# A change to a kernel

A Trainium2 kernel in raw Bass. Each change is traced through the code before it is run; then its result is given, and at the end why.

## The inputs

From the reference program:

~~~python
D_MODEL = 1024
BATCH = 1
SEQ = 256
DEPTH = 1
CHUNK = 64
Q_BLOCK = 2 * CHUNK
SB_HEADS = 8
SB_HEAD_DIM = 64
SB_WIDTH = SB_HEADS * SB_HEAD_DIM
SSM_GROUP = 16
SSM_WIDTH = 512
SSM_GROUPS = SSM_WIDTH // SSM_GROUP
SSM_STATE = 64
PLE_DIM = 256
N_EXPERTS = 32
TOP_K = 4
D_FF = D_MODEL
SWIGLU_LIMIT = 7.0
SWIGLU_ALPHA = 1.702
MOE_BLOCK = 256
EPS = 1e-6
IN_COLS = 3 * SB_WIDTH + SSM_WIDTH + 2 * D_MODEL
kernel_name = "hybrid_stickbreak_s5_moe_ple"
_drawn_inputs = setup_inputs
def setup_inputs(seed: int = 0) -> dict:
    key = jax.random.key(seed)
    ks = iter(jax.random.split(key, 40))
    f32 = jnp.float32
    L = DEPTH
    def nrm(shape, scale):
        return jax.random.normal(next(ks), shape, f32) * scale
    def gain(shape):
        return 1.0 + 0.05 * jax.random.normal(next(ks), shape, f32)
    n_idx = jnp.arange(SSM_STATE, dtype=f32)
    return {
        "x": nrm((BATCH, SEQ, D_MODEL), 1.0),
        "p": nrm((DEPTH, BATCH, SEQ, PLE_DIM), 1.0),
        "g_mix": gain((L, D_MODEL)),
        "w_in": nrm((L, D_MODEL, IN_COLS), D_MODEL ** -0.5),
        "g_q": gain((L, SB_HEAD_DIM)),
        "g_k": gain((L, SB_HEAD_DIM)),
        "w_attn_branch": nrm((L, SB_WIDTH, D_MODEL), SB_WIDTH ** -0.5),
        "a_re": -0.5 + nrm((L, SSM_GROUPS, SSM_STATE), 0.01),
        "a_im": math.pi * n_idx + nrm((L, SSM_GROUPS, SSM_STATE), 0.01),
        "log_dt": jax.random.uniform(next(ks), (L, SSM_GROUPS), f32,
                                     math.log(1e-3), math.log(1e-1)),
        "b_re": nrm((L, SSM_GROUPS, SSM_STATE, SSM_GROUP), (2 * SSM_GROUP) ** -0.5),
        "b_im": nrm((L, SSM_GROUPS, SSM_STATE, SSM_GROUP), (2 * SSM_GROUP) ** -0.5),
        "c_re": nrm((L, SSM_GROUPS, SSM_GROUP, SSM_STATE), (2 * SSM_STATE) ** -0.5),
        "c_im": nrm((L, SSM_GROUPS, SSM_GROUP, SSM_STATE), (2 * SSM_STATE) ** -0.5),
        "d_skip": gain((L, SSM_WIDTH)),
        "w_glu": nrm((L, SSM_WIDTH, 2 * D_MODEL), SSM_WIDTH ** -0.5),
        "b_glu": nrm((L, 2 * D_MODEL), 0.01),
        "w_out": nrm((L, D_MODEL, D_MODEL), D_MODEL ** -0.5),
        "g_ffn": gain((L, D_MODEL)),
        "w_router": nrm((L, D_MODEL, N_EXPERTS), D_MODEL ** -0.5),
        "b_router": nrm((L, N_EXPERTS), 0.01),
        "w_up": nrm((L, N_EXPERTS, D_MODEL, 2 * D_FF), D_MODEL ** -0.5),
        "b_up": nrm((L, N_EXPERTS, 2 * D_FF), 0.01),
        "w_down": nrm((L, N_EXPERTS, D_FF, D_MODEL), D_FF ** -0.5),
        "b_down": nrm((L, N_EXPERTS, D_MODEL), 0.01),
        "g_ple_gate": gain((L, D_MODEL)),
        "w_ple_gate": nrm((L, D_MODEL, D_MODEL), D_MODEL ** -0.5),
        "w_ple_proj": nrm((L, PLE_DIM, D_MODEL), PLE_DIM ** -0.5),
        "g_ple_post": gain((L, D_MODEL)),
    }
def setup_inputs(seed=0):
    import zlib
    import numpy as np
    out = dict(_drawn_inputs(seed))
    spreads = {}
    factors = {'g_q': 2.717,
     'g_k': 3.195,
     'a_re': 8.0,
     'b_re': 3.043,
     'b_im': 3.704,
     'b_glu': 5.382,
     'b_up': 8.0,
     'b_down': 8.0,
     'g_ple_gate': 6.874}
    for name, (base, spread) in spreads.items():
        noise = np.random.default_rng([zlib.crc32(name.encode()), seed]).standard_normal(out[name].shape)
        drawn = base * np.exp(spread * noise) if base else spread * noise
        out[name] = __import__('jax').numpy.asarray(drawn.astype(out[name].dtype))
    for name, factor in factors.items():
        out[name] = (out[name] * factor).astype(out[name].dtype)
    return out
~~~

## The kernel

This version passes the check below. Parts that the changes do not touch are left out, as marked.

~~~python
from contextlib import ExitStack
import concourse.bass as bass
from concourse import mybir
P = 128
HALF = P // 2
BANK = 512
NBANKS = 8
F32 = mybir.dt.float32
BF16 = mybir.dt.bfloat16
I32 = mybir.dt.int32
ALU = mybir.AluOpType
ACT = mybir.ActivationFunctionType
AX = mybir.AxisListType.X
# ... lines 14 to 28 left out
class Steps:
# ... lines 30 to 36 left out
    def link(self, ins):
        self.did(ins)
        self.settle()
        return ins
# ... lines 41 to 54 stand in the diff
    _, SEQ, D = x.shape
    PLE = p.shape[3]
    G, N = a_re.shape[1:]
    GC = b_re.shape[3]
    W = G * GC
    E = w_router.shape[2]
    F = w_down.shape[2]
    DH = g_q.shape[1]
    H = w_attn.shape[1] // DH
    TB = SEQ // P
    DT = D // P
    WT = W // P
    PAIRS = H // 2
    TILES = G * N // P
    assert (TB, DT, WT, PAIRS, TILES, E, F, PLE) == (2, 8, 4, 4, 16, 32, D, 2 * P)
    BANKS = order_of_banks()
    with ExitStack() as ctx:
# ... lines 72 to 81 left out
        small = sb("small", 680)
# ... lines 83 to 85 left out
        bank = [ctx.enter_context(nc.psum_tensor(f"bank{i}", [P, BANK], F32)) for i in range(NBANKS)]
        def area(at, *dims):
            n = 1
            for d in dims:
                n *= d
            ap = ring[:, at:at + n] if at < PLACES * PLACE else arena[:, at - PLACES * PLACE:at - PLACES * PLACE + n]
            if len(dims) == 2:
                return ap.rearrange("p (a b) -> p a b", a=dims[0])
            if len(dims) == 3:
                return ap.rearrange("p (a b c) -> p a b c", a=dims[0], b=dims[1])
            return ap
        def spread(ap, n):
            return ap.unsqueeze(2).broadcast_to([ap.shape[0], ap.shape[1], n])
        A_TC, A_Q, A_K, A_QT, A_KT, A_X, A_HT, A_V, A_UT, A_OT, A_GY, A_GATE, A_BT, A_CT = (
            0, 32768, 33792, 34816, 35840, 36864, 38912, 40960, 41984, 43008, 44032, 45056, 49152, 50176)
        X = area(A_X, TB, D)
        HT = area(A_HT, DT, SEQ)
        Q = area(A_Q, TB, 512)
        K = area(A_K, TB, 512)
        QT = area(A_QT, PAIRS, SEQ)
        KT = area(A_KT, PAIRS, SEQ)
        V = area(A_V, TB, 512)
        UT = area(A_UT, WT, SEQ)
        OT = area(A_OT, PAIRS, SEQ)
        GY = area(A_GY, WT, SEQ)
        COS = area(A_TC, TILES, SEQ)
        SIN = area(A_TC + 4096, TILES, SEQ)
        GATE = area(A_GATE, 2 * DT, SEQ)
        BT = area(A_BT, 2, WT, P)
        CT = area(A_CT, 3, WT, P)
        SQ = area(A_UT, 4, 512)
        SOFT = area(A_Q, 4, 384)
        PROB = area(A_GY, 2, 384)
        ROT = area(A_X, 3, 512)
# ... lines 120 to 125 stand in the diff
        C_MASK = area(A_GATE + 2560, 2, WT, P)
        S5 = area(A_GATE + 3584, 32, TILES)
        PR = area(A_OT, P)
        LDT = area(A_OT + 128, 2)
        SZ = area(A_X, 4, SEQ)
# ... lines 131 to 134 left out
        WPP = area(A_X, PLE // P, D)
        XS = area(A_V + 512, DT, CAP)
        ACTT = area(A_V + 1024, WT, P)
# ... lines 138 to 142 left out
        ACTS = area(A_V + 2048, 3, 512)
        PIN = area(A_V + 3584, TB, PLE)
        PLEV = area(A_X, TB, D)
        GPOST = area(A_BT, D)
        PT_IN = area(A_BT + 1024, PLE // P, SEQ)
        BDOWN = area(A_BT + 1536, 512)
# ... lines 149 to 157 left out
        WR = area(R0 + 612, DT, E)
        GT = area(A_BT + 2048, TB, P)
        GATES4 = area(A_BT + 2304, TB, P)
# ... lines 161 to 169 stand in the diff
        SSQ = small[:, 112:120]
        RSTD = small[:, 120:128]
        HSQ = small[:, 128:160]
        PARITY = small[:, 160:162]
        TOP8 = small[:, 162:178]
        NTOP = small[:, 178:180]
        SUM = small[:, 180:184]
        CNT = small[:, 184:186]
        BROUT = small[:, 186:218]
        AKC = small[:, 218:234]
        AKS = small[:, 234:250]
        AKT = small[:, 576:576 + 3 * TILES]
        ODD = small[:, 282:283]
        MARK_POOL, MARK = small[:, 283:284], small[:, 285:286]
        TABLE = small[:, 284:285]
        EYES = small[:, 624:624 + E + 1]
        EYES2 = small[:, 576:576 + E]
        PSQ = small[:, 288:292]
        PRT = small[:, 286:288]
        TRI = small[:, 320:448]
        ONES = small[:, 448:576]
# ... lines 191 to 197 stand in the diff
                 "down_bias_in gain_in gate_gain_in cast_set rest_set_0 rest_set_1 up_bias_in up_bias_set post_in ple_in pp_ms pp_root "
                 "gt_full gt_set bd_full bd_add over_done x3_set x3_sq x3_ms x3_root xt3_full xt3_set pg_full "
                 "pg_sig fin_set stored dve_step act_step pool_step").split()
        S = {n: sem(n) for n in names}
# ... lines 202 to 206 left out
        TURN = {k: (EARLY[i % 6], i // 6) for i, k in enumerate(W_ORDER)}
# ... lines 208 to 210 left out
        LAST_READ = {("in", 3): "u1", ("in", 0): "q1", ("in", 1): "k1", ("in", 2): "v1", ("attn", 0): "a3",
# ... lines 212 to 236 left out
        def expert_source(e, c, n=1):
            one = slice(e, e + 1) if isinstance(e, int) else bass.ds(e, 1)
            if c < 4:
                rows, k = w_up[0, one, 4 * P * (c // 2):4 * P * (c // 2 + 1), :], 2
            else:
                rows, k = w_down[0, one, :, :], 4
            if n == 2:
                return rows.rearrange("o (p k) n -> p (o k n)", p=P)
            return rows.rearrange("o (p h k) n -> p h (o k n)", p=P, k=k)[:, c % 2, :]
        PASSES = TB * P // CAP - 1
        def wait_full(eng, job):
            eng.wait_ge(full[BANKS[job][0]], BANKS[job][1] + 1)
        def release(ins, job):
            return ins.then_inc(free[BANKS[job][0]], 1)
        def released(eng, job):
            eng.wait_ge(free[BANKS[job][0]], BANKS[job][1] + 1)
        def ps(job):
# ... lines 254 to 260 stand in the diff
            tiles = slice(lo, lo + n)
            c_a, s_a = AKC[:, tiles], AKS[:, tiles]
            c_sq, s_sq, c_s = (AKT[:, TILES * i + lo:TILES * i + lo + n] for i in range(3))
            for level in range(LEVELS):
                k = 1 << level
                if level == 0:
                    st.did(eng.memset(COS[:, tiles, 0:1], 1.0))
                    st.link(eng.memset(SIN[:, tiles, 0:1], 0.0))
                c_k, s_k = spread(c_a, k), spread(s_a, k)
                tmp = area(tmp_at, n * k).rearrange("p (a b) -> p a b", a=n)
                c0, s0, c1, s1 = COS[:, tiles, 0:k], SIN[:, tiles, 0:k], COS[:, tiles, k:2 * k], SIN[:, tiles, k:2 * k]
                st.did(eng.tensor_tensor(tmp, s0, s_k, ALU.mult))
                tt(c1, c0, c_k, ALU.mult)
                st.did(eng.tensor_tensor(s1, s0, c_k, ALU.mult))
                tt(c1, c1, tmp, ALU.subtract)
                tt(tmp, c0, s_k, ALU.mult)
                tt(s1, s1, tmp, ALU.add)
                if level < LEVELS - 1:
                    st.did(eng.tensor_tensor(c_sq, c_a, c_a, ALU.mult))
                    st.did(eng.tensor_tensor(s_sq, s_a, s_a, ALU.mult))
                    tt(c_s, c_a, s_a, ALU.mult)
                    st.did(eng.tensor_tensor(c_a, c_sq, s_sq, ALU.subtract))
                    tt(s_a, c_s, c_s, ALU.add)
        GX, UG, UU, WTB, ATB, YB = 0, 1, 2, 3, 4, 5
        SCATTER = (6, 7, WTB, ATB)
        XT3B = (GX, UG, UU, YB)
# ... lines 287 to 302 stand in the diff
                sp.dma_start(X[:, t, :], x[0, t * P:(t + 1) * P, :]).then_inc(S[f"x_in_{t}"], 16)
            def source(key):
# ... lines 305 to 312 left out
            def load(at, src):
                sp.dma_start(place(at).rearrange("p (a n) -> p a n", a=src.shape[1]), src).then_inc(arrived[at], 16)
            def load_rows(at, src, n=1):
                sp.dma_start(place(at, n), src).then_inc(arrived[at], 16)
            held = {}
            for key in W_ORDER:
                at = TURN[key][0]
                if at in held:
                    wait_full(sp, held[at])
                src = source(key)
                if key == ("in", 0):
# ... lines 324 to 329 stand in the diff
                if key == ("in", 1):
                    sp.wait_ge(S["b_zero"], 1)
                    for r, src in enumerate((b_re, b_im)):
                        for q in range(2):
                            sp.dma_start(B_RAW[q * N:(q + 1) * N, r, :, q * GC:(q + 1) * GC],
                                         src[0].rearrange("(t q) n c -> q n t c", q=2)[q]).then_inc(S["bc_in"], 16)
                    for r, src in enumerate((c_re, c_im)):
                        sp.dma_start(C_RAW[:, r, :, :],
                                     src[0].rearrange("(b g) c n -> (g c) b n", b=WT)).then_inc(S["bc_in"], 16)
            released(sp, "y3")
            for i in range(PLACES):
                at = spot(0, i)
                if at in held:
                    wait_full(sp, held[at])
                elif at == PLACES - 1:
                    wait_full(sp, "lg")
                    sp.wait_ge(S["cast_set"], 3 * TB)
                load_rows(at, expert_source(i // PER_EXPERT, i % PER_EXPERT))
            def left(n, c):
                if c < 3:
                    sp.wait_ge(READ[c + 3], n - 1)
                else:
                    sp.wait_ge(READ[c - 3], n)
# ... lines 353 to 363 left out
            for i in range(PLACES, PER_EXPERT * FIRST):
                n, c = divmod(i, PER_EXPERT)
                load_piece(n, n, c)
            with sp.Fori(0, (LAST - FIRST) // PERIOD) as g:
# ... lines 368 to 373 left out
            for c, at in enumerate(GATE_AT):
                left(E, c)
                sp.dma_start(place(at), w_ple_gate[0, 4 * P * c:4 * P * (c + 1), :].rearrange("(p k) n -> p (k n)", p=P)).then_inc(
                    arrived[at], 16)
            sp.wait_ge(S["flag_set"], 1)
            crowd = sp.value_load(flag[0:1, 0:1], min_val=0, max_val=SEQ)
            with sp.If(crowd > CAP):
                sp.wait_ge(M["y_full"], E)
                with sp.Fori(0, E) as e:
                    with sp.Fori(0, PASSES) as j:
                        n = E + e * PASSES + j
                        for c in range(PER_EXPERT):
                            sp.wait_ge(READ[c], n)
                            load_rows(OVER[c], expert_source(e, c))
            for i, (t, cols, _) in enumerate(PARTS):
                sp.wait_ge(S["fin_set"], i + 1)
                sp.dma_start(out[0, t * P:(t + 1) * P, cols], X2[:, t, cols]).then_inc(S["stored"], 16)
            sp.wait_ge(S["stored"], 16 * len(PARTS))
        @block.gpsimd
        def _(pool):
            st = Steps(pool, S["pool_step"])
            for m, v in ((ident[:, :], 0.0), (neg_ones[:, :], -1.0), (neg_tri[:, :], -1.0), (TRI, 1.0), (ONES, 1.0),
# ... lines 396 to 407 left out
            st.settle()
            pool.sem_inc(S["ident_set"], 1)
# ... lines 410 to 419 stand in the diff
                released(pool, f"x{i}")
                if b and j == 0:
                    wait_full(pool, f"y{b - 1}")
                for s, table in enumerate((COS, SIN)):
                    pool.tensor_tensor(pairs(BACK[:, j, s, :]), pairs(ROT[:, i % 3, :]),
# ... lines 425 to 428 left out
            released(pool, "y3")
            for g in range(4):
                rows = slice(E * g, E * (g + 1))
                pool.dma_start(BDOWN[rows, :], b_down[0, :, 512 * (g % 2):512 * (g % 2 + 1)]).then_inc(S["down_bias_in"], 16)
                pool.dma_start(BUP_IN[rows, :], b_up[0, :, F * (g // 2):F * (g // 2 + 1)]).then_inc(S["up_bias_in"], 16)
# ... lines 434 to 437 left out
                pool.wait_ge(S["cast_set"], 2 * i + 2)
                pool.tensor_tensor(XN[:, 0, :], XN[:, 0, :], XB[:, i, 0, :], ALU.subtract).then_inc(S["rest_set_0"], 1)
# ... lines 440 to 447 stand in the diff
            for t in range(TB):
                act.wait_ge(S[f"x_in_{t}"], 16)
                act.activation(X_SQ[:, t, :], X[:, t, :], ACT.Square, accum_out=SSQ[:, t:t + 1]).then_inc(S["x_sq"], 1)
            for t in range(TB):
                act.wait_ge(S["x_ms"], t + 1)
                act.activation(RSTD[:, t:t + 1], SSQ[:, t:t + 1], ACT.Sqrt).then_inc(S["x_root"], 1)
            for i, job in enumerate(("q0", "q1", "k0", "k1")):
# ... lines 455 to 461 stand in the diff
            act.wait_ge(S["head_ms_all"], 1)
            act.activation(HSQ, HSQ, ACT.Sqrt).then_inc(S["head_root"], 1)
            for t in range(TB):
                wait_full(act, f"v{t}")
                release(act.activation(V[:, t, :], ps(f"v{t}")[:, :], ACT.Copy), f"v{t}")
            for r in range(2):
                wait_full(act, f"bt{r}")
                release(act.activation(BT[:, r, :, :], pairs(ps(f"bt{r}")[:, :], WT), ACT.Copy),
                        f"bt{r}")
            wait_full(act, "ct0")
            act.activation(CT[:, 0, :, :], pairs(ps("ct0")[:, :], WT), ACT.Copy)
            release(act.activation(CT[:, 1, :, :], pairs(ps("ct0")[:, :], WT), ACT.Copy, scale=-1.0),
                    "ct0")
            wait_full(act, "ct1")
            release(act.activation(CT[:, 2, :, :], pairs(ps("ct1")[:, :], WT), ACT.Copy, scale=-1.0),
                    "ct1")
            def gate(i):
                wait_full(act, f"g{i}")
                release(act.activation(GATE[:, 2 * i:2 * i + 2, :], pairs(ps(f"g{i}")[:, :]), ACT.Sigmoid), f"g{i}")
            BESIDE = {0: "u0", 1: "u1", 3: "g0", 5: "g1"}
            for s in range(PAIRS + 2):
                pair = (2 * s, 2 * s + 1) if s < PAIRS else ()
# ... lines 484 to 486 left out
                for h in (2 * s - 2, 2 * s - 1) if 1 <= s <= PAIRS else ():
# ... lines 488 to 490 left out
                    release(act.activation(PROB[:, h % 2, :], ps(f"z{h}")[:, 0:384], ACT.Exp),
                            f"z{h}")
                st.settle()
                for h in pair:
                    act.activation(SOFT[:, h % 4, :], SOFT[:, h % 4, :], ACT.Ln, bias=1.0).then_inc(S["soft_set"], 1)
# ... lines 496 to 499 left out
                if beside[0] == "u":
                    wait_full(act, beside)
                    release(act.activation(UT[:, 2 * i:2 * i + 2, :], pairs(ps(beside)[:, :]), ACT.Copy), beside)
                elif i < EARLY_GATES:
                    wait_full(act, beside)
                    release(act.activation(GATE[:, 2 * i:2 * i + 2, :], pairs(ps(beside)[:, :]), ACT.Copy), beside)
                else:
                    gate(i)
            for i in range(EARLY_GATES):
                released(act, f"g{i}")
# ... lines 510 to 513 left out
            for b in range(WT):
                released(act, f"y{b}")
                act.activation(GY[:, b, :], GY[:, b, :], ACT.Gelu_apprx_tanh).then_inc(S["gelu_set"], 1)
            for i in range(DT):
                wait_full(act, f"glu{i}")
# ... lines 519 to 525 stand in the diff
            act.dma_start(WR.rearrange("p (c k) n -> p c k n", k=4),
                          w_router[0].rearrange("(c p k) n -> p c k n", p=P, k=4)).then_inc(S["router_in"], 16)
            act.dma_start(GPLE.rearrange("p (c k) -> p c k", k=4),
# ... lines 529 to 533 left out
            for g in range(4):
                rows = slice(E * g, E * (g + 1))
                act.activation(BUP[rows, :].rearrange("p (m j) -> p m j", j=4),
                               BUP_IN[rows, :].rearrange("p (m h j) -> p h m j", h=2, j=4)[:, g % 2, :, :],
                               ACT.Copy).then_inc(S["up_bias_set"], 1)
            for t in range(TB):
                for c in range(2):
                    released(act, f"out{2 * t + c}")
# ... lines 542 to 544 left out
                if t == 0:
                    wait_full(act, "pt")
                    release(act.activation(PT_IN, pairs(ps("pt")[:, :], PLE // P), ACT.Copy), "pt")
            def embeddings(c):
                for t in range(TB):
                    wait_full(act, f"pp{TB * c + t}")
                for t in range(TB):
                    job = f"pp{TB * c + t}"
                    act.activation(PLEV[:, t, 512 * c:512 * (c + 1)], ps(job)[:, :], ACT.Copy)
                    release(act.activation(ps(job)[:, :], ps(job)[:, :], ACT.Square,
# ... lines 555 to 565 left out
            for t in range(TB):
                act.activation(GATES[:, t, :], LOGIT[:, t, 0:E], ACT.Exp, bias=NTOP[:, t:t + 1]).then_inc(S["exp_set"], 1)
# ... lines 568 to 570 left out
            def expert(m, n):
# ... lines 572 to 574 left out
                act.activation(ACTT, pairs(bank[ATB][:, :], WT), ACT.Copy).then_inc(m["at_set"], 1)
# ... lines 576 to 596 left out
            for i, (t, cols, at) in enumerate(PARTS):
# ... lines 598 to 601 left out
        def _(dve):
            st = Steps(dve, S["dve_step"])
            T = lambda i: S5[:, i, :]
            def ts(*a):
                return st.link(dve.tensor_scalar(*a))
            def tt(*a):
                return st.link(dve.tensor_tensor(*a))
            def stt(*a):
# ... lines 610 to 621 stand in the diff
                mean_plus_eps(SSQ[:, t:t + 1], D).then_inc(S["x_ms"], 1)
# ... lines 623 to 634 stand in the diff
                for k in range(TAYLOR - 1, 1, -1):
                    stt(y, y, 1.0 / k, z, ALU.mult, ALU.mult)
                    ts(y, y, 1.0, None, ALU.add)
# ... lines 638 to 640 left out
            LR, LI = PAR[:, P_ARE:P_ARE + TILES], PAR[:, P_AIM:P_AIM + TILES]
            expm1(T(0), PAR[:, P_LDT:P_LDT + TILES], T(1))
# ... lines 643 to 653 left out
            dve.tensor_scalar(T(10), T(10), PI_F32, -PI_F32, ALU.min, ALU.max).then_inc(S["angle_set"], 1)
# ... lines 655 to 657 left out
            st.link(dve.tensor_copy(AKS, T(12)))
# ... lines 659 to 665 left out
            st.link(dve.reciprocal(T(8), T(8)))
# ... lines 667 to 670 left out
            tt(T(18), T(7), LR, ALU.mult)
            tt(T(19), T(6), LI, ALU.mult)
            tt(T(18), T(18), T(19), ALU.subtract)
# ... lines 674 to 682 stand in the diff
            dve.wait_ge(S["odd_set"], 1)
            odd = ODD.bitcast(I32)
            ts(odd, odd, 4, 1, ALU.logical_shift_right, ALU.bitwise_and)
            st.link(dve.tensor_copy(PARITY[:, 1:2], odd))
            ts(PARITY[:, 0:1], PARITY[:, 1:2], -1.0, 1.0, ALU.mult, ALU.add)
            for r in range(2):
                for q in range(2):
                    st.did(dve.tensor_scalar(C_MASK[:, r, :, q * N:(q + 1) * N], C_RAW[:, r, :, :],
# ... lines 691 to 696 stand in the diff
            mean_plus_eps(HSQ, DH).then_inc(S["head_ms_all"], 1)
            dve.wait_ge(S["head_root"], 1)
            st.link(dve.reciprocal(HSQ, HSQ))
            for i in range(4):
                v = (Q, K)[i // 2][:, i % 2, :].rearrange("p (h d) -> p h d", h=H)
                released(dve, f"{'qk'[i // 2]}{i % 2}")
                dve.tensor_tensor(v, v, spread(HSQ[:, H * i:H * (i + 1)], DH), ALU.mult).then_inc(S["heads_set"], 1)
            for i in range(4):
                job = f"{'qk'[i // 2]}t{i % 2}"
# ... lines 706 to 712 stand in the diff
                    wait_full(dve, f"z{h}")
                    if h >= 4:
                        dve.wait_ge(S["cum_full"], h - 3)
                    ts(SOFT[:, h % 4, :], ps(f"z{h}")[:, 0:384], 0.0, -2.0, ALU.max, ALU.mult)
                    dve.tensor_tensor(SOFT[:, h % 4, :], SOFT[:, h % 4, :], ps(f"z{h}")[:, 0:384],
                                      ALU.add).then_inc(S["abs_set"], 1)
                for h in (2 * s, 2 * s + 1) if s < PAIRS else ():
                    dve.wait_ge(S["soft_set"], h + 1)
                    dve.scalar_tensor_tensor(SOFT[:, h % 4, :], ps(f"z{h}")[:, 0:384], 0.0, SOFT[:, h % 4, :],
                                             ALU.max, ALU.add).then_inc(S["sp_set"], 1)
                if s >= 2:
                    job = f"o{s - 2}"
                    wait_full(dve, job)
# ... lines 726 to 732 stand in the diff
                    wait_full(dve, f"a{i}")
                    released(dve, f"g{i}")
# ... lines 735 to 742 stand in the diff
                wait_full(dve, job)
                if i >= 3:
                    dve.wait_ge(S["back_set"], 2 * (i - 2))
                st.did(dve.tensor_tensor(pairs(m2), pairs(m1[:, :]), SIN[:, i:i + 1, :].broadcast_to([P, 2, SEQ]), ALU.mult))
                tt(pairs(m1[:, :]), pairs(m1[:, :]), COS[:, i:i + 1, :].broadcast_to([P, 2, SEQ]), ALU.mult)
# ... lines 748 to 751 left out
                release(dve.tensor_tensor_scan(m2[:, SEQ:], decay, m1[:, SEQ:], 0.0, ALU.mult, ALU.add), job)
# ... lines 753 to 757 left out
            released(dve, "a3")
            released(dve, "g7")
            for i in range(DT):
# ... lines 761 to 767 stand in the diff
                dve.tensor_tensor(GATE[:, i, :], GATE[:, i, :], z, ALU.add).then_inc(S["mixed_set"], 1)
            dve.wait_ge(S["x_again"], 16 * TB)
            for t in range(TB):
                for c in range(2):
# ... lines 772 to 774 left out
                    release(dve.tensor_tensor(part, part, ps(job)[:, :], ALU.add), job)
# ... lines 776 to 778 left out
                st.link(dve.reciprocal(RSTD[:, 2 + t:3 + t], RSTD[:, 2 + t:3 + t]))
# ... lines 780 to 784 left out
                for half in range(2):
                    job = f"xt{2 * t + half}"
                    wait_full(dve, job)
                    release(dve.tensor_tensor(H2T[:, 4 * half:4 * half + 4, t * P:(t + 1) * P], pairs(ps(job)[:, :], 4),
                                              spread(GFFN[:, 4 * half:4 * half + 4], P), ALU.mult), job)
# ... lines 790 to 799 left out
            def select_weighted(m, e, slots):
                for t in range(TB):
                    last = dve.tensor_scalar(pairs(WSEL[:, t, :]), slots.unsqueeze(1).broadcast_to([P, 2, CAP]),
# ... lines 803 to 812 left out
            st.link(dve.tensor_copy(SLOT, SLOT_I))
# ... lines 814 to 818 left out
            release(dve.tensor_copy(LOGIT[:, :, 0:E], ps("lg")[:, 0:TB * E].rearrange("p (t e) -> p t e", t=TB)), "lg")
            released(dve, "lg")
# ... lines 821 to 835 left out
            st.did(dve.scalar_tensor_tensor(RANK[:, :, 0:E], ps("rk")[:, 0:TB * E].rearrange("p (t e) -> p t e", t=TB), 1.0,
                                            CHOSEN, ALU.add, ALU.mult))
            release(dve.tensor_reduce(CNT[0:1, 0:1], ps("rk")[0:1, TB * E:TB * E + E], AX, ALU.max), "rk")
            released(dve, "rk")
            dve.tensor_copy(flag[0:1, 0:1], CNT[0:1, 0:1]).then_inc(S["flag_set"], 1)
            st.link(dve.tensor_scalar(RANK[:, :, 0:E], RANK[:, :, 0:E], -1.0, None, ALU.add))
            def gathered(m, n):
                dve.wait_ge(m["gx_full"], n + 1)
                dve.tensor_tensor(XS, pairs(bank[GX][:, :], DT), spread(GFFN, CAP),
# ... lines 845 to 868 left out
            def add_biases():
                for i in (3, 2, 0, 1):
                    t, c = divmod(i, 2)
# ... lines 872 to 889 left out
            st.link(dve.tensor_reduce(SUM[:, 0:TB], GATES, AX, ALU.add))
            st.link(dve.reciprocal(SUM[:, 0:TB], SUM[:, 0:TB]))
            tt(GATES, GATES, spread(SUM[:, 0:TB], E), ALU.mult)
            dve.tensor_copy(GATES4.rearrange("p t (g e) -> p t g e", g=4),
                            GATES.unsqueeze(2).broadcast_to([P, TB, 4, E])).then_inc(S["gates_ready"], 1)
            for c in range(2):
                for t in range(TB):
                    released(dve, f"pp{TB * c + t}")
# ... lines 898 to 901 left out
            st.link(dve.reciprocal(PRT, PRT))
# ... lines 903 to 928 left out
            for i in range(4):
                t, half = divmod(i, 2)
                dve.wait_ge(S["xt3_full"], i + 1)
                dve.tensor_tensor(XT3[:, 4 * half:4 * half + 4, t * P:(t + 1) * P], pairs(bank[XT3B[i]][:, :], 4),
                                  spread(GPLE[:, 4 * half:4 * half + 4], P), ALU.mult).then_inc(S["xt3_set"], 1)
# ... lines 934 to 937 left out
            for i, (t, cols, _) in enumerate(PARTS):
# ... lines 939 to 942 left out
        def _(pe):
            I = ident[:, :]
            def take(job):
                at, use = BANKS[job]
                if use:
                    pe.wait_ge(free[at], use)
                return bank[at]
            def done(ins, job):
                return ins.then_inc(full[BANKS[job][0]], 1)
# ... lines 952 to 969 stand in the diff
                    m = parts[i]
                    for k in range(n):
                        last = pe.matmul(b[:, SEQ * i:SEQ * (i + 1)], weight(key, a)[:, k, P * m:P * (m + 1)], rhs[:, k, :],
                                         start=(k == 0), stop=(k == n - 1))
                if 1 in halves:
                    done(last, job)
# ... lines 976 to 984 stand in the diff
                                     start=(k == 0), stop=(k == DT - 1))
                done(last, f"{name}{t}")
            def projected(job, *halves):
                i = int(job[1])
                n = 3 if job[0] == "u" else 4 + i // 2
# ... lines 990 to 998 stand in the diff
                b = take(job)
                pe.wait_ge(S["heads_set"], i + 1)
                for k in range(PAIRS):
                    last = pe.transpose(b[:, P * k:P * (k + 1)], (Q, K)[i // 2][:, i % 2, P * k:P * (k + 1)], I)
                done(last, job)
            tokens("v", 1)
            pe.wait_ge(S["bbar_set"], 1)
            for r in range(2):
                b = take(f"bt{r}")
                flat = B_BAR[:, r, :, :].rearrange("p t c -> p (t c)")
                for k in range(WT):
                    last = pe.transpose(b[:, P * k:P * (k + 1)], flat[:, P * k:P * (k + 1)], I)
                done(last, f"bt{r}")
            for r in range(2):
                b = take(f"ct{r}")
                for k in range(WT):
                    last = pe.transpose(b[:, P * k:P * (k + 1)], C_MASK[:, r, k, :], I)
                done(last, f"ct{r}")
            def s5_in(blk):
                bs = [take(f"x{4 * blk + j}") for j in range(4)]
                for r in range(2):
                    for j in range(4):
                        rows = slice(32 * j, 32 * j + 32)
                        last = pe.matmul(bs[j][:, SEQ * r:SEQ * (r + 1)], BT[rows, r, blk, :], UT[rows, blk, :],
                                         start=True, stop=True)
                        if r == 1:
                            done(last, f"x{4 * blk + j}")
            def s5_out(blk):
                b = take(f"y{blk}")
                pe.wait_ge(S["back_set"], 8 * (blk + 1))
                for k, (c, s, r) in enumerate(((0, 0, 0), (1, 1, 1), (2, 1, 0), (2, 0, 1))):
# ... lines 1030 to 1032 left out
                done(last, f"y{blk}")
            released(pe, "kt1")
            projected("u0", 0)
            for s in range(PAIRS + 2):
                if s < PAIRS:
                    zs = [take(f"z{2 * s + q}") for q in range(2)]
                    for k, (lo, n) in enumerate(((0, SEQ), (P, P))):
                        for q in range(2):
                            rows = slice(DH * q, DH * (q + 1))
                            pe.matmul(zs[q][:, SEQ * k:SEQ * k + n], KT[rows, s, P * k:P * (k + 1)], QT[rows, s, lo:lo + n],
                                      start=(k == 0), stop=False, skip_group_check=True)
                    for q in range(2):
# ... lines 1045 to 1047 left out
                        done(last, f"z{2 * s + q}")
                if 1 <= s <= PAIRS:
                    for h in (2 * s - 2, 2 * s - 1):
                        b, sp = ps(f"z{h}"), SOFT[:, h % 4, :]
                        pe.wait_ge(S["sp_set"], h + 1)
                        pe.matmul(b[:, 0:SEQ], neg_tri[:, :], sp[:, 0:SEQ], start=False, stop=True, skip_group_check=True)
                        pe.matmul(b[:, P:SEQ], neg_ones[:, :], sp[:, SEQ:], start=False, stop=True, skip_group_check=True)
                        pe.matmul(b[:, SEQ:SEQ + P], neg_tri[:, :], sp[:, SEQ:], start=False, stop=True,
                                  skip_group_check=True).then_inc(S["cum_full"], 1)
                if s >= 2:
                    b = take(f"o{s - 2}")
                    for k in range(2):
                        for q in range(2):
                            h = 2 * (s - 2) + q
                            released(pe, f"z{h}")
                            last = pe.matmul(b[DH * q:DH * (q + 1), P * k:SEQ], V[:, k, DH * h:DH * (h + 1)],
                                             PROB[:, q, SEQ * k:SEQ * (k + 1) - P * k],
                                             start=(k == 0), stop=(k == 1))
                    done(last, f"o{s - 2}")
# ... lines 1067 to 1075 left out
                else:
                    released(pe, "ct1")
                    released(pe, "u1")
# ... lines 1079 to 1184 left out
            def up_bias(m, n):
                pe.wait_ge(m["pick_set"], n + 1)
                for w in range(2):
                    for h in range(2):
                        rows = slice(E * (2 * w + h), E * (2 * w + h + 1))
# ... lines 1190 to 1206 left out
            def down(m, n, piece_in, bias_of_next=True):
                pe.wait_ge(m["act_set"], n + 1)
                rows = ACTS[:, 1, :].rearrange("p (m j) -> p j m", j=4)
# ... lines 1210 to 1229 left out
                for q in range(4):
                    t, c = divmod(q, 2)
                    rows = slice(HALF * c, HALF * (c + 1))
# ... lines 1233 to 1265 left out
            for i in range(4):
                t, c = divmod(i, 2)
                rows = slice(E * i, E * (i + 1))
# ... lines 1269 to 1302 left out
            for t in range(TB):
                pe.wait_ge(S["x3_set"], t + 1)
                for half in range(2):
                    rows = X2[:, t, 512 * half:512 * (half + 1)].rearrange("p (m k) -> p k m", k=4)
# ... lines 1307 to 1341 left out
~~~

## The check

Each version is built for the chip and then run in the instruction-level simulator with its race detector on. The run must end, and the outputs must be finite and agree with the reference within bounds. A version can fail by a data race, a semaphore race, a deadlock, NaN or inf, wrong values, a read of memory that it has not written, or a refusal by the build. The simulator fills memory that was never written with NaN and refuses most reads of bytes that still belong to an earlier tile.

## Change 1, to the kernel above

~~~diff
--- before.py
+++ after.py
@@ -41,14 +41,15 @@
 def order_of_banks():
     def x(blk):
         return [f"x{4 * blk + j}" for j in range(4)]
-    jobs = ["par", "ht0", "ht1", "ht2", "ht3", "q0", "q1", "k0", "k1", "v0", "qt0", "qt1", "kt0", "kt1", "v1"]
+    jobs = ["ht0", "ht1", "gm", "rs0", "ht2", "ht3", "rs1", "par", "q0", "q1", "par2", "k0", "k1", "v0", "qt0", "qt1", "kt0", "kt1", "v1"]
     jobs += ["bt0", "bt1", "ct0", "ct1", "u0", "z0", "z1", "u1", "z2", "z3", "z4", "z5", "o0", "g0", "z6", "z7", "o1"]
     jobs += ["o2", "g1", "o3", *x(0), "g2", *x(1), "g3", "y0", "g4", *x(2), "g5", "y1", "g6", *x(3), "g7", "y2"]
     jobs += ["a0", "a1", "a2", "y3", "a3"]
     jobs += [f"glu{i}" for i in range(8)]
     jobs += ["out0", "out1", "out2", "xt0", "xt1", "pt", "out3", "lg", "pp0", "xt2", "xt3", "pp1", "pp2",
              "rk", "pp3"]
-    return {name: (i % NBANKS, i // NBANKS) for i, name in enumerate(jobs)}
+    lead = -len(jobs) % NBANKS
+    return {name: ((i + lead) % NBANKS, i // NBANKS) for i, name in enumerate(jobs)}
 def hybrid_layer(nc, x, p, g_mix, w_in, g_q, g_k, w_attn, a_re, a_im, log_dt, b_re, b_im, c_re, c_im, d_skip,
                  w_glu, b_glu, w_out, g_ffn, w_router, b_router, w_up, b_up, w_down, b_down,
                  g_ple_gate, w_ple_gate, w_ple_proj, g_ple_post, out):
@@ -120,6 +121,9 @@
         BACK = area(A_Q, 4, 2, 512)
         X_SQ = area(A_TC, TB, D)
         DIAG = area(A_GY, TB, P)
+        GM = area(A_GY + 256, P)
+        PR2 = area(A_GY + 384, P)
+        ROOTS = area(A_GY + 512, TB, P)
         B_RAW = area(A_GATE, 2, TILES, 2 * GC)
         B_BAR = area(A_GATE + 1024, 2, TILES, 2 * GC)
         C_RAW = area(A_GATE + 2048, 2, WT, N)
@@ -161,9 +165,11 @@
         X3_SQ = area(A_GATE, TB, D)
         SELB = area(R0 + 868, CAP).bitcast(BF16).rearrange("p (t c) -> p t c", t=TB)
         PICK = area(R0 + 932, CAP)
-        NPAR = 78
-        PAR = small[:, 0:NPAR]
-        P_ARE, P_AIM, P_LDT, P_GMIX, P_DSKIP, P_BGLU, P_GQ, P_GK = 0, 16, 32, 48, 56, 60, 76, 77
+        NPAR, NPAR2 = 48, 22
+        PAR, PAR2 = small[:, 0:NPAR], small[:, NPAR:NPAR + NPAR2]
+        P_ARE, P_AIM, P_LDT = 0, 16, 32
+        P_DSKIP, P_BGLU, P_GQ, P_GK = 0, 4, 20, 21
+        GMIX = small[:, 70:70 + DT]
         RHO = small[:, 96:112]
         GFFN = small[:, 658:658 + DT]
         GPLE = small[:, 666:666 + DT]
@@ -191,7 +197,7 @@
         full = [sem(f"full{i}") for i in range(NBANKS)]
         free = [sem(f"free{i}") for i in range(NBANKS)]
         arrived = [sem(f"arrived{i}") for i in range(PLACES)]
-        names = ("x_in_0 x_in_1 half_in params_in dt_in bc_in ident_set odd_set b_zero x_sq x_ms x_root x_normal dt_rows angle_set "
+        names = ("x_in_0 x_in_1 half_in gain_mix_in params_in later_in dt_in bc_in ident_set odd_set b_zero x_sq x_ms x_root x_normal dt_rows angle_set "
                  "sine_set turn_set bbar_set pool_tables_set head_sq head_ms head_ms_all head_root heads_set "
                  "abs_set soft_set sp_set cum_full early_gates_set back_set gelu_set sz_set mixed_set x_again "
                  "x2_sq x2_ms x2_root x2_normal router_in slots_set logit_top exp_set chosen_set flag_set gates_ready "
@@ -254,7 +260,7 @@
             return bank[BANKS[job][0]]
         def pairs(ap, a=2):
             return ap.rearrange("p (a n) -> p a n", a=a)
-        LEVELS, SOON = SEQ.bit_length() - 1, 12
+        LEVELS = SEQ.bit_length() - 1
         def turn_tables(eng, st, lo, n, tmp_at):
             def tt(*a):
                 return st.link(eng.tensor_tensor(*a))
@@ -287,16 +293,15 @@
         PARTS = [(0, slice(0, 512), 6), (0, slice(512, D), 7), (1, slice(0, 512), WTB), (1, slice(512, 768), ATB),
                  (1, slice(768, D), GX)]
         block = ctx.enter_context(nc.Block())
-        def parameter_rows():
-            rows = [(P_ARE, a_re[0].rearrange("(t q) n -> t (q n)", q=2), TILES),
-                    (P_AIM, a_im[0].rearrange("(t q) n -> t (q n)", q=2), TILES),
-                    (P_GMIX, g_mix[0].rearrange("(k p) -> k p", p=P), DT),
-                    (P_DSKIP, d_skip[0].rearrange("(k p) -> k p", p=P), WT),
-                    (P_BGLU, b_glu[0].rearrange("(k p) -> k p", p=P), 2 * DT)]
-            both = [(PR[at:at + n, :], src) for at, src, n in rows]
+        def poles():
+            return [(PR[P_ARE:P_ARE + TILES, :], a_re[0].rearrange("(t q) n -> t (q n)", q=2)),
+                    (PR[P_AIM:P_AIM + TILES, :], a_im[0].rearrange("(t q) n -> t (q n)", q=2))]
+        def later_rows():
+            rows = [(PR2[P_DSKIP:P_DSKIP + WT, :], d_skip[0].rearrange("(k p) -> k p", p=P)),
+                    (PR2[P_BGLU:P_BGLU + 2 * DT, :], b_glu[0].rearrange("(k p) -> k p", p=P))]
             for at, g in ((P_GQ, g_q), (P_GK, g_k)):
-                both += [(PR[at:at + 1, h * DH:(h + 1) * DH], g) for h in range(2)]
-            return both
+                rows += [(PR2[at:at + 1, h * DH:(h + 1) * DH], g) for h in range(2)]
+            return rows
         @block.sync
         def _(sp):
             for t in range(TB):
@@ -324,6 +329,8 @@
                     half = place(at).rearrange("p (a n) -> p a n", a=DT)
                     sp.dma_start(half[:, 0:DT // 2, :], src[:, 0:DT // 2, :]).then_inc(S["half_in"], 16)
                     sp.dma_start(half[:, DT // 2:, :], src[:, DT // 2:, :]).then_inc(arrived[at], 16)
+                    for to, row in later_rows():
+                        sp.dma_start(to, row).then_inc(S["later_in"], 16)
                 else:
                     load(at, src)
                 held[at] = LAST_READ[key]
@@ -410,10 +417,8 @@
             pool.iota(ODD.bitcast(I32), [[0, 1]], base=0, channel_multiplier=1).then_inc(S["odd_set"], 1)
             pool.memset(area(A_GATE, 2 * TILES * 2 * GC), 0.0).then_inc(S["b_zero"], 1)
             pool.wait_ge(S["turn_set"], 1)
-            for lo, n, tmp_at in ((0, SOON, A_X + 512), (SOON, TILES - SOON, A_X + 1536)):
-                turn_tables(pool, st, lo, n, tmp_at)
-                st.link(pool.memset(MARK_POOL, 0.0))
-                pool.sem_inc(S["pool_tables_set"], 1)
+            turn_tables(pool, st, 0, TILES, A_X)
+            pool.memset(MARK_POOL, 0.0).then_inc(S["pool_tables_set"], 1)
             released(pool, "o3")
             for i in range(TILES):
                 b, j = divmod(i, 4)
@@ -440,8 +445,9 @@
         @block.scalar
         def _(act):
             st = Steps(act, S["act_step"])
+            act.dma_start(GM[0:DT, :], g_mix[0].rearrange("(k p) -> k p", p=P)).then_inc(S["gain_mix_in"], 16)
             act.dma_start(LDT[32:48, :], log_dt[0].rearrange("(t q) -> t q", q=2)).then_inc(S["dt_in"], 16)
-            for at, src in parameter_rows():
+            for at, src in poles():
                 act.dma_start(at, src).then_inc(S["params_in"], 16)
             act.wait_ge(S["ident_set"], 1)
             act.activation(RSTD[:, 0:TB], ident[:, 0:TB], ACT.Sqrt)
@@ -455,7 +461,7 @@
                 wait_full(act, job)
                 act.activation(SQ[:, i, :], ps(job)[:, :], ACT.Square).then_inc(S["head_sq"], 1)
                 release(act.activation((Q, K)[i // 2][:, i % 2, :], ps(job)[:, :], ACT.Copy), job)
-                if i == 1:
+                if i == 0:
                     act.wait_ge(S["angle_set"], 1)
                     act.activation(S5[:, 12, :], S5[:, 10, :], ACT.Sin).then_inc(S["sine_set"], 1)
                     act.activation(S5[:, 13, :], S5[:, 10, :], ACT.Sin, scale=0.5).then_inc(S["sine_set"], 1)
@@ -519,7 +525,7 @@
                 if i >= 4:
                     act.wait_ge(S["mixed_set"], i - 3)
                 act.activation(SZ[:, i % 4, :], ps(f"glu{i}")[:, SEQ:2 * SEQ], ACT.Sigmoid,
-                               bias=PAR[:, P_BGLU + DT + i:P_BGLU + DT + i + 1]).then_inc(S["sz_set"], 1)
+                               bias=PAR2[:, P_BGLU + DT + i:P_BGLU + DT + i + 1]).then_inc(S["sz_set"], 1)
             act.wait_ge(S["mixed_set"], DT)
             act.dma_start(GFFN.rearrange("p (c k) -> p c k", k=4),
                           g_ffn[0].rearrange("(c p k) -> p c k", p=P, k=4)).then_inc(S["gain_in"], 16)
@@ -610,12 +616,8 @@
                 return st.link(dve.scalar_tensor_tensor(*a))
             def mean_plus_eps(ap, n):
                 return dve.tensor_scalar(ap, ap, 1.0 / n, EPS, ALU.mult, ALU.add)
-            dve.wait_ge(S["dt_in"], 16)
-            dve.tensor_copy(PR[32:48, :].rearrange("p (q n) -> p q n", q=2),
-                            spread(LDT[32:48, :], N)).then_inc(S["dt_rows"], 1)
-            wait_full(dve, "par")
-            release(dve.tensor_copy(PAR, ps("par")[:, 0:NPAR]), "par")
-            released(dve, "par")
+            wait_full(dve, "gm")
+            release(dve.tensor_copy(GMIX, ps("gm")[:, 0:DT]), "gm")
             dve.wait_ge(S["ident_set"], 1)
             for t in range(TB):
                 dve.wait_ge(S["x_sq"], t + 1)
@@ -623,12 +625,26 @@
                 dve.wait_ge(S["x_root"], t + 1)
                 st.link(dve.reciprocal(RSTD[:, t:t + 1], RSTD[:, t:t + 1]))
                 dve.tensor_scalar(DIAG[:, t, :], ident[:, :], RSTD[:, t:t + 1], None, ALU.mult).then_inc(S["x_normal"], 1)
-            for i in range(4):
-                t, half = divmod(i, 2)
-                wait_full(dve, f"ht{i}")
-                release(dve.tensor_tensor(HT[:, 4 * half:4 * half + 4, t * P:(t + 1) * P], pairs(ps(f"ht{i}")[:, :], 4),
-                                          spread(PAR[:, P_GMIX + 4 * half:P_GMIX + 4 * half + 4], P), ALU.mult),
-                        f"ht{i}")
+                if t == 0:
+                    dve.wait_ge(S["dt_in"], 16)
+                    dve.tensor_copy(PR[32:48, :].rearrange("p (q n) -> p q n", q=2),
+                                    spread(LDT[32:48, :], N)).then_inc(S["dt_rows"], 1)
+            released(dve, "gm")
+            for t in range(TB):
+                wait_full(dve, f"rs{t}")
+                release(dve.tensor_copy(ROOTS[:, t, :], ps(f"rs{t}")[:, 0:P]), f"rs{t}")
+                released(dve, f"rs{t}")
+                for half in range(2):
+                    job = f"ht{2 * t + half}"
+                    wait_full(dve, job)
+                    for k in range(4 * half, 4 * half + 4):
+                        at = P * (k % 4)
+                        last = dve.scalar_tensor_tensor(HT[:, k, t * P:(t + 1) * P], ps(job)[:, at:at + P], GMIX[:, k:k + 1],
+                                                        ROOTS[:, t, :], ALU.mult, ALU.mult)
+                    release(last, job)
+            wait_full(dve, "par")
+            release(dve.tensor_copy(PAR, ps("par")[:, 0:NPAR]), "par")
+            released(dve, "par")
             def expm1(y, v, z):
                 ts(z, v, 1.0 / 2 ** SQUARINGS, None, ALU.mult)
                 ts(y, z, 1.0 / TAYLOR, 1.0, ALU.mult, ALU.add)
@@ -674,9 +690,8 @@
             tt(T(18), T(18), T(8), ALU.mult)
             dve.wait_ge(S["bc_in"], 16 * 6)
             fr, fi = spread(T(16), 2 * GC), spread(T(18), 2 * GC)
-            scratch = area(A_X, TILES, 2 * GC)
+            scratch = area(A_BT, TILES, 2 * GC)
             for r, (f0, f1, op) in enumerate(((fr, fi, ALU.subtract), (fi, fr, ALU.add))):
-                released(dve, "ht3")
                 st.did(dve.tensor_tensor(B_BAR[:, r, :, :], B_RAW[:, 0, :, :], f0, ALU.mult))
                 tt(scratch, B_RAW[:, 1, :, :], f1, ALU.mult)
                 tt(B_BAR[:, r, :, :], B_BAR[:, r, :, :], scratch, op)
@@ -691,6 +706,9 @@
                                              PARITY[:, q:q + 1], None, ALU.mult))
             st.settle()
             dve.memset(MARK, 0.0).then_inc(S["bbar_set"], 1)
+            wait_full(dve, "par2")
+            release(dve.tensor_copy(PAR2, ps("par2")[:, 0:NPAR2]), "par2")
+            released(dve, "par2")
             dve.wait_ge(S["head_sq"], 4)
             dve.tensor_reduce(HSQ, SQ.rearrange("p i (h d) -> p (i h) d", h=H), AX, ALU.add).then_inc(S["head_ms"], 1)
             dve.wait_ge(S["head_ms"], 1)
@@ -706,7 +724,7 @@
                 wait_full(dve, job)
                 dst, col, scale = ((QT, P_GQ, DH ** -0.5), (KT, P_GK, 1.0))[i // 2]
                 t = i % 2
-                release(dve.tensor_scalar(dst[:, :, t * P:(t + 1) * P], pairs(ps(job)[:, :], PAIRS), PAR[:, col:col + 1],
+                release(dve.tensor_scalar(dst[:, :, t * P:(t + 1) * P], pairs(ps(job)[:, :], PAIRS), PAR2[:, col:col + 1],
                                           scale, ALU.mult, ALU.mult), job)
             for s in range(PAIRS + 2):
                 for h in (2 * s, 2 * s + 1) if s < PAIRS else ():
@@ -726,7 +744,7 @@
                     release(dve.tensor_copy(OT[:, s - 2, :], ps(job)[:, 0:SEQ]), job)
             def y_out(b):
                 wait_full(dve, f"y{b}")
-                release(dve.scalar_tensor_tensor(GY[:, b, :], UT[:, b, :], PAR[:, P_DSKIP + b:P_DSKIP + b + 1],
+                release(dve.scalar_tensor_tensor(GY[:, b, :], UT[:, b, :], PAR2[:, P_DSKIP + b:P_DSKIP + b + 1],
                                                  ps(f"y{b}")[:, 0:SEQ], ALU.mult, ALU.add), f"y{b}")
             def mix_attention():
                 for i in range(4):
@@ -735,8 +753,8 @@
                     release(dve.tensor_tensor(GATE[:, 2 * i:2 * i + 2, :], GATE[:, 2 * i:2 * i + 2, :],
                                               pairs(ps(f"a{i}")[:, :]), ALU.mult), f"a{i}")
             for i in range(TILES):
-                if i in (0, SOON):
-                    dve.wait_ge(S["pool_tables_set"], 1 + i // SOON)
+                if i == 0:
+                    dve.wait_ge(S["pool_tables_set"], 1)
                 b, j = divmod(i, 4)
                 job = f"x{i}"
                 m1, m2 = ps(job), ROT[:, i % 3, :]
@@ -761,7 +779,7 @@
                 job = f"glu{i}"
                 z = SZ[:, i % 4, :]
                 dve.wait_ge(S["sz_set"], i + 1)
-                release(dve.scalar_tensor_tensor(z, ps(job)[:, 0:SEQ], PAR[:, P_BGLU + i:P_BGLU + i + 1], z,
+                release(dve.scalar_tensor_tensor(z, ps(job)[:, 0:SEQ], PAR2[:, P_BGLU + i:P_BGLU + i + 1], z,
                                                  ALU.add, ALU.mult), job)
                 released(dve, job)
                 tt(z, z, GATE[:, DT + i, :], ALU.mult)
@@ -952,18 +970,31 @@
             def arrive(key):
                 at, use = TURN[key]
                 pe.wait_ge(arrived[at], 16 * (use + 1))
-            pe.wait_ge(S["ident_set"], 1)
-            pe.wait_ge(S["params_in"], 16 * 9)
-            pe.wait_ge(S["dt_rows"], 1)
-            done(pe.transpose(take("par")[:, 0:NPAR], PR[0:NPAR, :], I[0:NPAR, 0:NPAR]), "par")
-            for i in range(4):
+            def raw(i):
                 t, half = divmod(i, 2)
                 b = take(f"ht{i}")
+                pe.wait_ge(S[f"x_in_{t}"], 16)
+                for k in range(4):
+                    last = pe.transpose(b[:, P * k:P * (k + 1)], X[:, t, P * (4 * half + k):P * (4 * half + k + 1)], I)
+                done(last, f"ht{i}")
+            def roots(t):
+                b = take(f"rs{t}")
                 pe.wait_ge(S["x_normal"], t + 1)
-                for k in range(4):
-                    last = pe.matmul(b[:, P * k:P * (k + 1)], X[:, t, P * (4 * half + k):P * (4 * half + k + 1)],
-                                     DIAG[:, t, :], start=True, stop=True)
-                done(last, f"ht{i}")
+                done(pe.matmul(b[:, 0:P], ONES, DIAG[:, t, :], start=True, stop=True), f"rs{t}")
+            def parameters(job, rows, n):
+                done(pe.transpose(take(job)[:, 0:n], rows[0:n, :], I[0:n, 0:n]), job)
+            pe.wait_ge(S["ident_set"], 1)
+            raw(0)
+            raw(1)
+            pe.wait_ge(S["gain_mix_in"], 16)
+            parameters("gm", GM, DT)
+            roots(0)
+            raw(2)
+            raw(3)
+            roots(1)
+            pe.wait_ge(S["params_in"], 16 * 2)
+            pe.wait_ge(S["dt_rows"], 1)
+            parameters("par", PR, NPAR)
             def columns(job, key, a, parts, rhs, n=DT, halves=(0, 1)):
                 b = ps(job) if 0 not in halves else take(job)
                 for i in halves:
@@ -976,9 +1007,9 @@
             def tokens(name, t):
                 n = "qkv".index(name)
                 b = take(f"{name}{t}")
-                if n == 0:
-                    released(pe, f"ht{2 * t + 1}")
                 for k in range(DT):
+                    if n == 0 and k % 4 == 0:
+                        released(pe, f"ht{2 * t + k // 4}")
                     if t == 0 and k == (DT // 2 if n == 0 else 0):
                         arrive(("in", n))
                     last = pe.matmul(b[:, :], HT[:, k, t * P:(t + 1) * P], weight(("in", n), DT)[:, k, :],
@@ -990,9 +1021,12 @@
                 arrive(("in", n))
                 columns(job, ("in", n), DT, (2 * (i % 2), 2 * (i % 2) + 1), HT, halves=halves or (0, 1))
             pe.wait_ge(S["half_in"], 16)
-            for name in "qk":
-                for t in range(TB):
-                    tokens(name, t)
+            tokens("q", 0)
+            tokens("q", 1)
+            pe.wait_ge(S["later_in"], 16 * 6)
+            parameters("par2", PR2, NPAR2)
+            tokens("k", 0)
+            tokens("k", 1)
             tokens("v", 0)
             for i in range(4):
                 job = f"{'qk'[i // 2]}t{i % 2}"
~~~

### Trace

1. Hunks in diff order.
- `order_of_banks`: the head list loses the leading "par" and gains gm, rs0, rs1, par2, with par moved back. Banks become `(i + lead) % NBANKS`.
- Areas: GM, PR2 and ROOTS at A_GY+256, +384 and +512.
- `small`: PAR is 0:48, PAR2 48:70, GMIX 70:78.
- Semaphores: gain_mix_in and later_in are added. SOON is gone.
- `poles()` gives 2 DMAs on the ACT queue and `later_rows()` 6 on SP. The GM DMA goes on the ACT queue.
- Pool: one `turn_tables` over 16 tiles with tmp at A_X, and one increment of pool_tables_set.
- ACT: the Sin block moves from i==1 to i==0, and the bias comes from PAR2.
- DVE: gm copy, dt rows inside t==0, ROOTS copies, HT by `scalar_tensor_tensor`, then the par copy. Scratch moves to A_BT, and par2 is copied after bbar_set.
- PE: raw transposes, `roots`, and `parameters` three times. `tokens` waits per half.

2. Bank arithmetic. The old list has 15+17+28+5+8+15 = 88 names. The new head has 19, so 92 in all, and lead = -92 % 8 = 4. Banks and uses: ht0 4/0, ht1 5/0, gm 6/0, rs0 7/0, ht2 0/0, ht3 1/0, rs1 2/0, par 3/0, q0 4/1, q1 5/1, par2 6/1, k0 7/1, k1 0/1, v0 1/1, qt0 2/1, qt1 3/1, kt0 4/2, kt1 5/2, v1 6/2, bt0 7/2. Does `i // NBANKS` still count the uses of one bank? Names on one bank are 8 apart, so the use numbers run 0, 1, 2 without a gap. bt0 was index 15, bank 7, and is now index 19, bank 7. Every job from bt0 on keeps its bank, and pp3 (index 91) stays on bank 7. Banks 4 to 7 end with 12 uses and banks 0 to 3 with 11. Printed code takes these counts only from BANKS; the hand-over to the expert phase is left out and cannot be judged.

3. PE order against the list: raw(0), raw(1), gm, roots(0), raw(2), raw(3), roots(1), par, q0, q1, par2, k0, k1, v0. That is list order, so each `full` value belongs to its own job. First reuses: q0 waits `free[4] >= 1` (ht0), q1 `free[5] >= 1` (ht1), par2 `free[6] >= 1` (gm), k0 `free[7] >= 1` (rs0), v1 `free[6] >= 2` (par2). Could `wait_full(dve, "ht0")`, full[4] >= 1, be met by q0? q0 cannot be written until ht0 is released.

4. Startup cycle? DVE first waits for gm. PE reaches gm after ident_set, x_in_0 (raw(0) and raw(1) both have t = 0) and gain_mix_in, none of which comes from DVE. ACT gives x_sq, DVE x_ms, ACT x_root, DVE x_normal = 1, which frees roots(0). For t==0 DVE waits dt_in, a DMA, and sets dt_rows. x_normal = 2 then frees roots(1), and par waits params_in 32 = 2 DMAs and dt_rows 1. DVE does not wait for rs0 until both DIAG tiles are written. No cycle.

5. Is HT right? `pe.transpose` puts X[token, feature] at [feature, token], fp32 in and out. roots gives the sum over q of ONES[q,p]*DIAG[q,j] = rstd[j] on every partition p. The DVE instruction computes (ht * GMIX[:,k]) * ROOTS. For half 1, k = 4..7 and at = 0, 128, 256, 384, matching raw's column order. GMIX[p,k] = g_mix[128k+p]. ONES is memset on Pool before `st.settle()` and ident_set, though lines 396-407 are left out. Each instruction has one PSUM tensor input, which the Trainium skill's PSUM page allows.

6. Same-engine reads after writes. The Trainium skill's VectorE page says that a pointer scalar can be stale without a semaphore. GMIX is copied under release gm, and `released(dve, "gm")` precedes its use. ROOTS has `released(dve, f"rs{t}")`, PAR `released(dve, "par")`, and PAR2 `released(dve, "par2")` before the QT/KT reads. RSTD's reciprocal is linked before DIAG.

7. Only the last of four HT writes releases. Does it cover the first three? The Trainium skill's TensorE and PSUM pages call the VectorE queue strict FIFO, and the release fires when the fourth, later instruction completes. PE then reads HT k=0..3 after `released(pe, "ht0")` and k=4..7 after ht1; for t=1, ht2 and ht3. k, v and u follow q on the same queue.

8. PR and PR2. PE reads PR[0:48]: rows 0-15 and 16-31 by DMA, 32-47 by the DVE copy. SQ covers A_UT up to 44032 and so includes PR and LDT at A_OT. SQ[2] is written only after k0 is full, which follows par on PE. PR2 at 44416 lies outside SQ. Its rows are 0-3, 4-19, 20 and 21, the last two in halves, so all 22 rows are written by 1+1+2+2 = 6 DMAs; PE waits 96. GM's 8 rows are waited for at 16. PROB covers A_GY to A_GY+768 and overwrites DIAG, GM, PR2 and ROOTS. ACT writes it only after z jobs, which PE issues after par2 and after the HT releases that close the ROOTS reads.

9. tmp at A_X: at level 7, k = 128, n*k = 2048, exactly A_X to A_X+2048, ending where HT starts (38912). Is X still being read? DVE waits ht0..ht3 full and x_sq 2 before the pole arithmetic, and turn_set comes from that later chain (its increment line is left out). Pool therefore writes after the PE and ACT reads. The old scratch at A_X would have collided here, but it now sits at A_BT, 512 of 1024 columns. ACT writes BT after bt0, which PE makes after bbar_set, itself after `st.settle()`. That also disposes of the removed `released(dve, "ht3")`.

10. Pool tail. The last `tt(s1, s1, tmp, ALU.add)` is linked, so the table writes are complete before the MARK_POOL memset increments. COS and SIN at 0..8192 overlay X_SQ, which is finished at x_sq. DVE waits `pool_tables_set` 1 at i == 0, before it writes ROT over tmp. The printed waits ask for no 2.

11. ACT at i == 0 now waits angle_set before draining q1. Does DVE need q1 for the angles? It needs par, which PE issued before q0, then its own arithmetic. While ACT waits, PE can fill q1, par2, k0, k1 and v0, whose banks were released by DVE. DVE asks for par2 after bbar_set; par2 needs later_in, which SP issues at ("in", 0) without waiting for DVE. `head_sq` 4 follows once ACT continues. No loop forms.

12. Index moves: BGLU 4..19 (bias at 4+8+i up to 19), DSKIP 0..3, GQ 20, GK 21, all inside 22 columns. ACT's PAR2 read at glu is ordered through free[6] >= 2 on v1 and the later full waits. PAR columns 0..47 serve ARE, AIM and LDT. small 48:70 and 70:78 stay below RHO at 96.

13. Weighing: no fault is found in the printed lines. The riskiest new access is Pool's tmp over all of X while DVE builds B_BAR. It is closed by `scratch = area(A_BT, TILES, 2 * GC)`, the ht waits ahead of turn_set, and the pool_tables_set wait before ROT. Uncertainty remains in the left-out hand-over to the expert banks. The forecast is a pass.

Verdict before the run: it passes the check (chance of passing: 86 in 100).

### Result

The version passed the check. It also gave the right result on a Trainium2 chip.

## Why change 1 passed

A near version deadlocked:

~~~text
DeadlockException: Deadlock detected!
simulate(): machine quiescent with 17 timeline(s) still parked — deadlock:
  Core 0: ACT waits for PE, PE waits for ACT.
  The program has branches, so an instruction said to be still to come may never run.
  Core 0: ACT is stuck at I-741 (Activation, kernel.py:558): full3 (Sem103) is 11 and must be >= 12. PE I
~~~

From that version to this one:

~~~diff
--- before.py
+++ after.py
@@ -49,5 +49,6 @@
     jobs += ["out0", "out1", "out2", "xt0", "xt1", "pt", "out3", "lg", "pp0", "xt2", "xt3", "pp1", "pp2",
              "rk", "pp3"]
-    return {name: (i % NBANKS, i // NBANKS) for i, name in enumerate(jobs)}
+    lead = -len(jobs) % NBANKS
+    return {name: ((i + lead) % NBANKS, i // NBANKS) for i, name in enumerate(jobs)}
 def hybrid_layer(nc, x, p, g_mix, w_in, g_q, g_k, w_attn, a_re, a_im, log_dt, b_re, b_im, c_re, c_im, d_skip,
                  w_glu, b_glu, w_out, g_ffn, w_router, b_router, w_up, b_up, w_down, b_down,
~~~

The easiest place to break was the bank map. The head grows from 15 names to 19, so the list grows from 88 to 92. The end of the kernel also uses fixed banks, `GX, UG, UU, WTB, ATB, YB = 0, 1, 2, 3, 4, 5`. With plain `i % NBANKS`, every job from bt0 on moves by four banks. `lead = -len(jobs) % NBANKS` gives 4 and cancels that: bt0 stays on bank 7, rk on bank 6 and pp3 on bank 7. Use numbers stay `i // NBANKS`, and names on one bank are still eight apart, so `take`, `release` and `wait_full` agree.

Without `lead`, pp3 (index 91) falls on bank 3, which is WTB, with use 11. `wait_full(eng, job)` then asks for full3 >= 12. The message shows ACT at an Activation with full3 at 11 needing 12, in a cycle with PE. The blocked job is therefore pp3, the only one with that bank and count. Likely PE reaches fixed-bank expert work that needs ACT before it issues pp3; the message does not name PE's wait, and the PE lines are left out. The rule comes from the code: rotating jobs and fixed-bank work share banks, so the tail must end on the banks that PE's order was written for.

The trace in hindsight. The forecast was right. Step 2 decided it: "Every job from bt0 on keeps its bank", with lead 4 and 92 names, recounts correctly. It did not say what breaks without the rotation, and step 13 put the main risk on Pool's tmp instead. Step 2 left the expert hand-over open, and the simulator and chip results settle it for this version. Step 5 rested on left-out lines for ONES, step 9 for turn_set, and step 11 on the order of W_ORDER for later_in. Step 7 took completion order from a FIFO queue, which is an inference; the Trainium skill says that the DRAIN is not a data-visibility fence.

To carry over. When names are added to a rotating PSUM bank list whose tail shares banks with fixed-bank work, recompute the bank and use number of the last jobs, and check that they still land on the banks that the later work expects.
